# A change to a kernel

A Trainium2 kernel in raw Bass. Each change is traced through the code before it is run; then its result is given, and at the end why.

## The inputs

From the reference program:

~~~python
D_MODEL = 1024
BATCH = 1
SEQ = 1024
DEPTH = 1
DEC_BATCH = 8
DEC_SEQ = 1
PAST_LEN = 1024
PAGE_SIZE = 128
DIL_GROUPS = ((128, 1), (512, 4), (2048, 16))
N_GROUPS = len(DIL_GROUPS)
HEADS_PER_GROUP = 4
ATT_HEADS = N_GROUPS * HEADS_PER_GROUP
ATT_HEAD_DIM = 64
ATT_WIDTH = ATT_HEADS * ATT_HEAD_DIM
ATT_OUT_WIDTH = HEADS_PER_GROUP * ATT_HEAD_DIM
ALIBI_EXP = 8.0
DN_HEADS = 4
DN_HEAD_DIM = 128
DN_WIDTH = DN_HEADS * DN_HEAD_DIM
DN_CONV = 4
DN_CHUNK = 64
DT_MIN = 1e-3
DT_MAX = 1e-1
D_FF = 2816
FFN_CONV = 3
DEEPNORM_ALPHA = (2 * DEPTH) ** 0.25
DEEPNORM_BETA = (8 * DEPTH) ** -0.25
LN_EPS = 1e-5
RMS_EPS = 1e-6
OFF_DN_QKV = 3 * ATT_WIDTH
OFF_DN_Z = OFF_DN_QKV + 3 * DN_WIDTH
OFF_DN_BETA = OFF_DN_Z + DN_WIDTH
OFF_DN_A = OFF_DN_BETA + DN_HEADS
OFF_GATE = OFF_DN_A + DN_HEADS
IN_WIDTH = OFF_GATE + 2 * D_MODEL
kernel_name = 'hybrid_dilated_attn_gated_deltanet_convffn_deepnorm_step'
~~~

The reference program's inputs, by name, type and shape:

~~~text
x_prompt: float32 [1, 1024, 1024]
x_sample: float32 [8, 1, 1024]
cache_kv_w128: float32 [1, 8, 128, 2, 4, 64]
cache_kv_w512: float32 [1, 8, 512, 2, 4, 64]
cache_kv_w2048: float32 [1, 8, 1024, 2, 4, 64]
state_dn_conv: float32 [1, 8, 3, 1536]
state_dn_S: float32 [1, 8, 4, 128, 128]
state_ffn_conv: float32 [1, 8, 2, 2816]
w_in: float32 [1, 1024, 6408]
w_dn_conv: float32 [1, 4, 1536]
dn_a_log: float32 [1, 4]
dn_dt_bias: float32 [1, 4]
dn_onorm_w: float32 [1, 128]
w_att_out: float32 [1, 256, 1024]
w_dn_out: float32 [1, 512, 1024]
w_o: float32 [1, 1024, 1024]
ln1_g: float32 [1, 1024]
ln1_b: float32 [1, 1024]
w_up: float32 [1, 1024, 5632]
w_ffn_conv: float32 [1, 3, 2816]
b_ffn_conv: float32 [1, 2816]
w_down: float32 [1, 2816, 1024]
ln2_g: float32 [1, 1024]
ln2_b: float32 [1, 1024]
~~~

## The kernel

This version passes the check below. Parts that the changes do not touch are left out, as marked.

~~~python
import numpy as np
import concourse.bass as bass
from concourse import mybir
from contextlib import ExitStack
F32 = mybir.dt.float32
F32R = mybir.dt.float32r
ALU = mybir.AluOpType
ACT = mybir.ActivationFunctionType
AX = mybir.AxisListType
P = 128
D_MODEL, SEQ, SAMPLES = 1024, 1024, 8
D_FF = 2816
# ... lines 13 to 15 left out
DN_H, DN_D = 4, 128
TOK = SEQ + SAMPLES
THIRDS = 3
TW = TOK // THIRDS
# ... lines 20 to 51 left out
SPOTS, SPOT = 4, TW // 4
PAIRS = KT // 2
# ... lines 54 to 61 left out
def third(j):
    return slice(j * TW, (j + 1) * TW)
def build(nc, I, O):
    ctx = ExitStack()
    with ctx:
        def sem(name):
            return ctx.enter_context(nc.semaphore(name))
        def held(stack, name, shape, dt=F32):
            return stack.enter_context(nc.sbuf_tensor(name, shape, dt))
# ... lines 71 to 80 left out
        ident = cst[:, C_ID:C_ID + P]
# ... lines 82 to 160 left out
        late = ExitStack()
        with late:
            hh = held(late, "hh", [P, THIRDS, KT, TW], F32R)
            hl = held(late, "hl", [P, THIRDS, KT, TW], F32R)
            acc = held(late, "acc", [P, KT, TOK])
            ab = held(late, "ab", [P, 2 + TOK])
            cc = held(late, "cc", [P, TOK])
            gl = held(late, "gl", [P, TOK])
# ... lines 169 to 175 stand in the diff
            dwh = held(part, "dwh", [P, KT - 1, PIECES[-1] * P], F32R)
            dwl = held(part, "dwl", [P, KT - 1, PIECES[-1] * P], F32R)
            dws = held(part, "dws", [P, KT - 3, PIECES[-1] * P])
        U = ctx.enter_context(nc.psum_tensor("U", [P, 3, 512], F32))
        B34 = ctx.enter_context(nc.psum_tensor("B34", [P, 2, 512], F32))
        B56 = ctx.enter_context(nc.psum_tensor("B56", [P, 2, 512], F32))
# ... lines 182 to 202 left out
        small_step = sem("small_step")
        sample_rows = sem("sample_rows")
        samp_in, samp_pe, samp_act, samp_dve = sem("samp_in"), sem("samp_pe"), sem("samp_act"), sem("samp_dve")
        dcst_in, dn_in, z_in, att_in = sem("dcst_in"), sem("dn_in"), sem("z_in"), sem("att_in")
# ... lines 207 to 215 stand in the diff
        last_in = [sem(f"last_in{n}") for n in range(3)]
        ds_in, ds_pe, ds_act, ds_dve, ds_scaled, ds_prod, ds_new, ds_o = (
            sem(n) for n in ("ds_in", "ds_pe", "ds_act", "ds_dve", "ds_scaled", "ds_prod", "ds_new", "ds_o"))
        half_set = sem("half_set")
# ... lines 220 to 256 left out
        class Steps:
            def __init__(self, eng, s):
                self.eng, self.s, self.base, self.n = eng, s, 0, 0
            def item(self, index, per):
                self.base, self.n, self.per = index * per, 0, per
            def link(self, ins):
                self.n += 1
                ins.then_inc(self.s, 1)
                self.eng.wait_ge(self.s, self.base + self.n)
# ... lines 266 to 321 left out
        def tiles():
            u = U_GATE + EARLY
            for i, n in enumerate(BESIDE_TILE):
# ... lines 325 to 341 left out
            return tuple(h[:, f // 2 - 1].rearrange("p k t -> p (k t)")[:, c] for h in (hh, hl))
        def last_slices():
            for j in range(THIRDS):
# ... lines 345 to 350 stand in the diff
            for n in LAST_SUMS.get(s, (s - 1,)):
                SUMMED[n] = s
        def two(q):
            return slice(2 * q, 2 * q + 2)
        def ffn_tiles(eng, f0, n):
            if f0 == 0:
                yield from peeled(0, 2)
                yield from pairs(eng, 2, n - 2)
            else:
# ... lines 360 to 365 stand in the diff
            for n in PIECES:
                yield n, f0, u0, before
                f0, u0, before = f0 + n, u0 + 2 * n + KT, before + 3 * KT
        block = ctx.enter_context(nc.Block())
        @block.sync
        def _(sp):
# ... lines 372 to 454 left out
            def decays(t):
                sp.dma_start(ET[:].rearrange("p h q -> p (h q)"), g_scr[t:t + 1, :].to_broadcast([P, DN_H * P])).then_inc(
# ... lines 457 to 510 left out
            def x_of(f, n):
                sp.dma_start(acc[:, bass.ds(f, n), :], I["xT"][:, bass.ds(f, n), :]).then_inc(acc_in, 16)
# ... lines 513 to 543 left out
            for j in range(THIRDS):
                for q in range(PAIRS):
                    sp.wait_ge(ln_aff, (THIRDS + j) * PAIRS + q + 1)
                    sp.dma_start(O["y"][:, two(q), third(j)], acc[:, two(q), third(j)]).then_inc(y_stored, 16)
            sp.wait_ge(y_stored, 16 * THIRDS * PAIRS)
# ... lines 549 to 551 left out
        def _(pool):
            def low(u, par):
                pool.wait_ge(w_hi, u + 1)
                nc.gpsimd.tensor_tensor(wl[:, par, :], stage[:, par, :], wh[:, par, :].bitcast(F32),
                                        ALU.subtract).then_inc(w_lo, 1)
# ... lines 557 to 587 left out
            def root(ln, j):
                pool.wait_ge(ln_var, ln * THIRDS + j + 1)
                nc.gpsimd.tensor_tensor(lst[0:SPOT, j, 8:12], lst[0:SPOT, j, 4:8], mhalf[0:SPOT, 0:SPOTS], ALU.pow).then_inc(
                    ln_root, 1)
            def h_lows(j, q):
                pool.wait_ge(h_high, j * PAIRS + q + 1)
                nc.gpsimd.tensor_tensor(hl[:, j, two(q), :], acc[:, two(q), third(j)], hh[:, j, two(q), :].bitcast(F32),
                                        ALU.subtract).then_inc(h_low, 1)
# ... lines 596 to 598 left out
            for f in range(2, KT):
                a, b = mix_weights(f)
                pool.wait_ge(w_hi, U_MIX + f + 1)
                nc.gpsimd.tensor_tensor(b, stage[:, f % 2, :], a.bitcast(F32), ALU.subtract).then_inc(w_lo, 1)
            root(0, 0)
            root(0, 1)
            low(U_FFN, 0)
            low(U_FFN + 1, 1)
            for q in range(PAIRS):
# ... lines 608 to 610 left out
            root(0, 2)
# ... lines 612 to 614 left out
            for u, par, _ in pairs(pool, U_FFN + 3, U_LAST - U_FFN - 2):
                low(u, 1 - par)
            for u in range(U_LAST + 1, UNITS):
                n = u - U_LAST - 1
# ... lines 619 to 626 stand in the diff
                hi, lo = x or (xh, xl)
                for n, (k, xk) in enumerate(ks):
                    w = slice(k * P, (k + 1) * P)
                    for m, (a, b) in enumerate(((wh, hi), (wl, hi), (wh, lo))):
                        col = b[:, j, xk, :] if hi is hh else b[:, xk, third(j)]
# ... lines 632 to 643 left out
            ba_bank = (B34[0:16, 0, 0:TW], B34[0:16, 1, 0:TW], B56[0:16, 0, 0:TW])
            pe.wait_ge(wba_split, 2)
            for k in range(KT):
# ... lines 647 to 649 left out
                for j in range(THIRDS):
                    nc.tensor.matmul(ba_bank[j], wbr[:, k, :], xh[:, k, third(j)], start=first, stop=False)
                for j in range(THIRDS):
                    nc.tensor.matmul(U[:, j, 0:TW], wh[:, 0, w], xh[:, k, third(j)], start=first, stop=False)
                pe.wait_ge(w_lo, 1)
                for j in range(THIRDS):
                    nc.tensor.matmul(U[:, j, 0:TW], wl[:, 0, w], xh[:, k, third(j)], start=False, stop=False)
                pe.wait_ge(x_lo, k + 1)
                for j in range(THIRDS):
                    ins = nc.tensor.matmul(ba_bank[j], wbr[:, k, :], xl[:, k, third(j)], start=False, stop=last)
                if last:
                    ins.then_inc(ba_rows, 1)
                for j in range(THIRDS):
                    ins = nc.tensor.matmul(U[:, j, 0:TW], wh[:, 0, w], xl[:, k, third(j)], start=False, stop=last)
# ... lines 664 to 679 left out
            for b, par, g, n, prev, kind in blocks_of(pe):
# ... lines 681 to 696 left out
                for j in range(2):
                    ins = nc.tensor.transpose(B7[:, j * P:(j + 1) * P], v_st[:, j, :], ident)
# ... lines 699 to 703 left out
                for slot in range(HPG):
                    for part in range(parts):
                        c = ((slot % 2) * 2 + part) * P
                        ins = nc.tensor.transpose(B56[:, slot // 2, c:c + P], pb[:, slot, part, :], ident)
# ... lines 708 to 720 left out
            def quarter(u, par, j, c):
                if c == 0:
                    pe.wait_ge(taken, u * 3 + (j - 2))
                for m in range(4 * c, 4 * c + 4):
                    a, x = ((wh, xh), (wl, xh), (wh, xl))[m % 3]
                    k = m // 3
                    ins = nc.tensor.matmul(U[:, j, 0:TW], a[:, par, k * P:(k + 1) * P], x[:, k, third(j)],
# ... lines 728 to 824 left out
            for i, u, units in tiles():
# ... lines 826 to 866 left out
                for lv in range(LEVELS):
# ... lines 868 to 877 left out
                    elif lv == LEVELS - 2:
                        for h, n, r, c in quarter_blocks((0, 2)):
                            ins = nc.tensor.matmul(B56[QUARTER[n + 1], 1, c], Lo32[r, h, :], X[r, h, :], start=True,
                                                   stop=True)
                    else:
                        pe.wait_ge(xt_diag, i * 2 + 1)
                        for h in range(DN_H):
                            ins = nc.tensor.matmul(B56[HI, 1, h * HB:(h + 1) * HB], Loff[LO, h, :], Xw[LO, h, :],
# ... lines 886 to 891 left out
                    if lv == 5:
# ... lines 893 to 895 left out
                        for n in range(2):
                            ins = nc.tensor.transpose(B34[:, 0, n * P:(n + 1) * P], ao[:].rearrange(
                                "p h e -> p (h e)")[:, n * P:(n + 1) * P], ident)
# ... lines 899 to 905 left out
                    if lv < LEVELS - 2:
                        for h, n, r, c in quarter_blocks():
                            ins = nc.tensor.matmul(B56[r, 0, c], XTq[r, h, :], Y[r, h, :], start=True, stop=True)
# ... lines 909 to 911 left out
                    elif lv == LEVELS - 2:
                        for h, n, r, c in quarter_blocks((1,)):
                            ins = nc.tensor.matmul(B56[r, 0, c], XTq[r, h, :], Y[r, h, :], start=True, stop=True)
# ... lines 915 to 935 left out
            nc.tensor.matmul(B34[:, 1, 64:128], s64[0:64, 1, 0:1].to_broadcast([64, P]), ident[0:64, 0:64], start=True,
# ... lines 937 to 947 left out
            for n in range(8):
                h, b0 = n // 2, n % 2 * 4
                pe.wait_ge(ds_scaled, n + 1)
                bank = B56[:, n % 2, :]
                nc.tensor.matmul(bank, dcst[:, D_ONE:D_ONE + P], sdv[:, n % 2].rearrange("p i k -> p (i k)"),
                                 start=True, stop=False)
                for i in range(4):
                    col = h * SAMPLES + b0 + i
                    ins = nc.tensor.matmul(bank[:, i * P:(i + 1) * P], s64[:, 4, col:col + 1].to_broadcast([P, P]),
# ... lines 957 to 967 left out
            nc.tensor.matmul(B34[:, 1, 64:96], s64[0:32, 1, 1:2].to_broadcast([32, P]), ident[0:32, 0:32], start=True,
                             stop=True).then_inc(ds_pe, 1)
            beside.rest()
            dbank = (B34[:, 0, :], B34[:, 1, :], B56[:, 0, :])
# ... lines 972 to 980 left out
                    products(dbank[j][:, 0:TW], par, j, [(k, k) for k in range(2, 6)], (oh, ol)).then_inc(slice_done, 1)
            for f in range(2):
                branch(f, f, f == 0)
# ... lines 984 to 990 stand in the diff
                    for w in range(SPOTS):
                        a, c = j * TW + w * SPOT, 8 * j + n * SPOTS + w
# ... lines 993 to 1008 stand in the diff
                pe.wait_ge(w_lo, u + 1)
                products(U[:, j, 0:TW], par, j, ks, parts).then_inc(slice_done, 1)
            def last_later(u, n, before, last, count, read=None):
# ... lines 1012 to 1021 left out
            def mix_products(f, j, s, ks, first=True, last=True):
                a, b = mix_weights(f)
                for k in ks:
                    c = slice(k * P, (k + 1) * P)
                    for m, (w, x) in enumerate(((a, xh), (b, xh), (a, xl))):
                        ins = nc.tensor.matmul(U[:, s % 3, 0:TW], w[:, c], x[:, k, third(j)],
                                               start=first and k == ks[0] and m == 0, stop=last and k == ks[-1] and m == 2)
                return ins
            for f, j, s in mix_slices():
# ... lines 1031 to 1041 left out
                beside = {15: (ln_stats, 0), 16: (ln_stats, 1), 17: (ln_spread, 0), 18: (ln_spread, 1)}.get(s)
# ... lines 1043 to 1053 left out
            def first_tile():
                pe.wait_ge(w_lo, U_FFN + 1)
                for j in range(THIRDS):
# ... lines 1057 to 1060 left out
                    for q in range(PAIRS):
                        pe.wait_ge(h_low, j * PAIRS + q + 1)
                        ffn_slice(OPEN_A[j], 0, j, slice(2 * q, 2 * q + 2), q == 0, q == PAIRS - 1)
# ... lines 1064 to 1120 left out
        def _(act):
# ... lines 1122 to 1124 left out
            act.dma_start(bac[:], I["bac"].to_broadcast([P, 2, DN_H])).then_inc(consts_in, 16)
            def high(u, par):
                act.wait_ge(w_in[par], (u - par) * 8 + 16)
                after(act, slice_done, u * 3 - 3)
                nc.scalar.activation(wh[:, par, :], stage[:, par, :], ACT.Copy).then_inc(w_hi, 1)
            def take(u, j, dst):
                act.wait_ge(slice_done, u * 3 + (j + 1))
                nc.scalar.activation(dst, U[:, j, 0:TW], ACT.Copy).then_inc(taken, 1)
            act.wait_ge(wba_in, 16)
            nc.scalar.activation(wbr[:, :, 0:8], wba[:], ACT.Copy).then_inc(wba_split, 1)
            high(0, 0)
            for k in range(KT):
                act.wait_ge(x_in[k // 2], 16)
                nc.scalar.activation(xh[:, k, :], xraw[:, k, :], ACT.Copy).then_inc(x_hi, 1)
# ... lines 1139 to 1146 left out
            nc.scalar.activation(babuf[:, 2], babuf[:, 0], ACT.Tanh, scale=0.5).then_inc(ba_act, 1)
            nc.scalar.activation(babuf[:, 4], babuf[:, 3], ACT.Exp, scale=-1.0).then_inc(ba_act, 1)
# ... lines 1149 to 1152 left out
            for b, par, g, n, prev, kind in blocks_of(act):
# ... lines 1154 to 1166 left out
                nc.scalar.activation(vtok[:, par, :], B7[:, 0:256], ACT.Copy).then_inc(v_taken, 1)
# ... lines 1168 to 1183 left out
                nc.scalar.activation(dst, src, ACT.Copy).then_inc(pt_taken, 1)
# ... lines 1185 to 1188 left out
                if kind == "dn":
                    act.wait_ge(conv_step, f * CONV_STEPS + CONV_STEPS)
                    nc.scalar.activation(thb[:, 0:SEQ], cb[:, 0:SEQ], ACT.Tanh, scale=0.5).then_inc(conv_tanh, 1)
                elif kind == "z":
                    act.wait_ge(taken, u * 3 + 3)
                    nc.scalar.activation(thb[:], pre[:, par, 3:3 + TOK], ACT.Tanh, scale=0.5).then_inc(conv_tanh, 1)
                    if isinstance(b, int) and b == 2 * BLOCKS + 4:
                        act.wait_ge(conv_step, 12 * CONV_STEPS + SAMPLE_STEPS)
                        nc.scalar.activation(sacc[:, 1], sacc[:, 0], ACT.Tanh, scale=0.5).then_inc(sample_rows, 1)
            def start_unit(u, par):
                high(u + 1, 1 - par)
            def quarter(u, par, j, c):
                if c == 5:
# ... lines 1202 to 1204 left out
                    nc.scalar.activation(gth[:, par, third(j)], U[:, j, 0:TW], ACT.Tanh, scale=0.5).then_inc(taken, 1)
# ... lines 1206 to 1212 left out
            nc.scalar.activation(flat[:, 2048:2304], B7[0:SAMPLES, 0:256], ACT.Copy).then_inc(samp_act, 1)
            act.wait_ge(samp_act, 1)
            nc.scalar.activation(sq[:, :, 0, :], sq[:, :, 0, :], ACT.Copy, scale=HD ** -0.5).then_inc(samp_act, 1)
# ... lines 1216 to 1218 left out
            nc.scalar.activation(qb[:, 2, :], B34[:, 1, 0:256], ACT.Copy).then_inc(samp_act, 1)
# ... lines 1220 to 1229 left out
            nc.scalar.activation(oh[:, 0:2, SEQ:TOK], osp, ACT.Copy).then_inc(ao_high, 1)
# ... lines 1231 to 1236 left out
            nc.scalar.activation(onh[:], cst[:, C_ON:C_ON + 1], ACT.Copy, scale=0.5).then_inc(cf_act, 1)
            nc.scalar.activation(gT[:], B56[0:DN_H * TILES, 0, 0:P], ACT.Copy).then_inc(g_turned, 1)
# ... lines 1239 to 1245 left out
            def decayed_out(t):
                act.wait_ge(ks_done, t + 1)
                after(act, of_low, t)
                for h in range(DN_H):
                    ins = nc.scalar.activation(of[:, h, :], B34[:, 1, h * P:(h + 1) * P], ACT.Identity, bias=0.0,
                                               scale=cf[:, 1, t * DN_H + h:t * DN_H + h + 1])
                ins.then_inc(qs_taken, 1)
            def update_of(t):
                act.wait_ge(u_done, t + 1)
                nc.scalar.activation(us[:], B34[:, 0, :], ACT.Copy, scale=-1.0).then_inc(u_taken, 1)
# ... lines 1256 to 1258 left out
            def out_high(t):
                act.wait_ge(of_ready, t + 1)
                nc.scalar.activation(oh[:, 2:6, t * P:(t + 1) * P], of[:], ACT.Copy).then_inc(of_high, 1)
# ... lines 1262 to 1264 left out
            for i, u, units in tiles():
                beside = Beside(u, u % 2, units, quarter, start_unit)
                f_turn, f_keys, f_mask, f_x, f_level, f_scan = FILLS[units]
                if i < TILES:
                    act.wait_ge(front_done, i * 4 + 1)
                    nc.scalar.activation(sqk[:].rearrange("p h k -> p (h k)"), B7[:, :], ACT.Square, scale=0.5).then_inc(
# ... lines 1271 to 1284 left out
                nc.scalar.activation(sqq[:].rearrange("p h k -> p (h k)"), B56[:, 0, :], ACT.Square, scale=0.5).then_inc(
# ... lines 1286 to 1291 left out
                nc.scalar.activation(X[:], four(B56[:, 0, 0:4 * QB]), ACT.Copy).then_inc(x_taken, 1)
                beside.run(f_x)
                for lv in range(LEVELS):
                    act.wait_ge(y_done, i * LEVELS + (lv + 1))
                    if lv < LEVELS - 1:
                        nc.scalar.activation(Y[:], four(B56[:, 1, 0:4 * QB]), ACT.Copy).then_inc(y_taken, 1)
                    else:
                        nc.scalar.activation(Yw[HI], four(B56[HI, 1, 0:4 * HB]), ACT.Copy).then_inc(y_taken, 1)
                    if lv == LEVELS - 2:
# ... lines 1301 to 1303 left out
                        for n in range(2):
                            nc.scalar.activation(Xw[QUARTER[n], :, n * QB:(n + 1) * QB], X[QUARTER[n]], ACT.Copy)
                        for n in (2, 3):
                            ins = nc.scalar.activation(XTf[QUARTER[n], :, n * QB:(n + 1) * QB], XTq[QUARTER[n]], ACT.Copy)
                        ins.then_inc(xt_diag, 1)
                        for n in (0, 1):
                            ins = nc.scalar.activation(XTf[QUARTER[n], :, n * QB:(n + 1) * QB], XTq[QUARTER[n]], ACT.Copy)
# ... lines 1311 to 1324 left out
                nc.scalar.activation(oh[:, 0:2, i * P:(i + 1) * P], B34[:, 0, 0:256].rearrange(
                    "p (n k) -> p n k", n=2), ACT.Copy).then_inc(ao_high, 1)
# ... lines 1327 to 1333 left out
            nc.scalar.activation(s64[:, 0, :], sin[:, 0:8, :].rearrange("p h b -> p (h b)"), ACT.Square,
                                 scale=0.5).then_inc(ds_act, 1)
# ... lines 1336 to 1340 left out
            nc.scalar.activation(oh[:, 2:6, SEQ:TOK], sof[:], ACT.Copy).then_inc(of_high, 1)
            def merge_high(f):
                for j in range(THIRDS):
                    act.wait_ge(merged, f * 3 + (j + 1))
                    nc.scalar.activation(xh[:, bass.ds(f, 1), third(j)].squeeze(1), cc[:, third(j)], ACT.Copy,
                                         scale=0.5).then_inc(m_high, 1)
            for f, par, _ in pairs(act, 0, KT):
                high(f + (U_BRANCH + 1), 1 - par)
                merge_high(f)
            def square(f, j, s, count):
                act.wait_ge(used, count)
# ... lines 1352 to 1358 stand in the diff
                                               bias=cst[:, b + f:b + f + 1], scale=cst[:, g + f:g + f + 1])
                ins.then_inc(ln_aff, 1)
                if ln == 0:
                    act.wait_ge(ln_aff, j * PAIRS + q + 1)
                    act.wait_ge(slice_done, MIX_SLICE + 2 * KT + 4 + 2 * j)
                    nc.scalar.activation(hh[:, j, two(q), :], acc[:, two(q), third(j)], ACT.Copy).then_inc(h_high, 1)
            def mix_high(f):
                act.wait_ge(w_in[f % 2], (U_MIX + f - f % 2) * 8 + 16)
                nc.scalar.activation(mix_weights(f)[0], stage[:, f % 2, :], ACT.Copy).then_inc(w_hi, 1)
            def ffn_high(n):
                act.wait_ge(w_in[n], U_FFN * 8 + 16)
                act.wait_ge(slice_done, MIX_SLICE + 2 * KT + n + 1)
                nc.scalar.activation(wh[:, n, :], stage[:, n, :], ACT.Copy).then_inc(w_hi, 1)
# ... lines 1372 to 1374 left out
            for f, j, s in mix_slices():
# ... lines 1376 to 1380 left out
                for pair in MIX_AFFINE.get(s, ()):
                    affine(0, *pair)
            affine(0, 1, 3)
            def open_copy(j):
                act.wait_ge(slice_done, U_FFN * 3 + 2 * j + 1)
                nc.scalar.activation(ab[:, 2 + j * TW:2 + (j + 1) * TW], OPEN_A[j], ACT.Copy).then_inc(a_taken, 1)
            open_copy(0)
            for q in range(PAIRS - 1):
                affine(0, 2, q)
            open_copy(1)
            affine(0, 2, PAIRS - 1)
            open_copy(2)
            for n, f0, u0, before in pieces():
                for p, par, i in ffn_tiles(act, f0, n):
# ... lines 1395 to 1398 left out
                    for j in range(0 if opening(f0, p) else THIRDS):
                        act.wait_ge(slice_done, u * 3 + (j + 1))
                        nc.scalar.activation(ab[:, 2 + j * TW:2 + (j + 1) * TW], U[:, j, 0:TW], ACT.Copy).then_inc(
# ... lines 1402 to 1407 left out
                    for j in range(THIRDS):
                        act.wait_ge(f_prod, F * 3 + (THIRDS + j + 1))
                        nc.scalar.activation(xh[:, bass.ds(p, 1), third(j)].squeeze(1), cc[:, third(j)],
                                             ACT.Copy).then_inc(f_high, 1)
# ... lines 1412 to 1416 left out
            for u in range(U_LAST + 1, UNITS):
# ... lines 1418 to 1422 left out
                src = stage[:, u % 2, 0:PIECES[-1] * P] if n < 2 else dws[:, n - 2, :]
                nc.scalar.activation(dwh[:, n, :], src, ACT.Copy).then_inc(w_hi, 1)
            act.wait_ge(f_low, FT)
# ... lines 1426 to 1434 stand in the diff
        def _(dve):
            nc.vector.memset(pre[:, 0, 0:3], 0.0).then_inc(zeroed, 1)
            nc.vector.memset(pre[:, 1, 0:3], 0.0).then_inc(conv_out, 1)
# ... lines 1438 to 1440 left out
            nc.vector.tensor_tensor(wbr[:, :, 8:16], wba[:], wbr[:, :, 0:8].bitcast(F32), ALU.subtract).then_inc(
                wba_split, 1)
            for k in range(KT):
                dve.wait_ge(x_hi, k + 1)
                nc.vector.tensor_tensor(xl[:, k, :], xraw[:, k, :], xh[:, k, :].bitcast(F32),
                                        ALU.subtract).then_inc(x_lo, 1)
            dve.wait_ge(ba_rows, 1)
            for j in range(THIRDS):
                src = (B34[0:16, 0, 0:TW], B34[0:16, 1, 0:TW], B56[0:16, 0, 0:TW])[j]
                ins = nc.vector.tensor_copy(cb[0:16, third(j)], src)
# ... lines 1451 to 1461 left out
            st.link(nc.vector.tensor_tensor(babuf[:, 1], babuf[:, 1], bac[:, 1, :].unsqueeze(1).to_broadcast(
# ... lines 1463 to 1472 left out
            st.link(nc.vector.scalar_tensor_tensor(babuf[:, 1], babuf[:, 1], -1.0, bac[:, 0, :].unsqueeze(1)
                                                   .to_broadcast([P, 9, DN_H]), ALU.mult, ALU.mult))
# ... lines 1475 to 1479 left out
            def sample_conv():
                tap = lambda i: cst[:, C_DNW:C_FFW].rearrange("p (f i) -> p f i", i=4)[:, :, i].unsqueeze(2).to_broadcast(
# ... lines 1482 to 1487 left out
            for b, par, g, n, prev, kind in blocks_of(dve):
# ... lines 1489 to 1493 left out
                for dst, tile, scale in ((q_st[:], 0, HD ** -0.5), (k_st[:, par], 2, 1.0)):
                    ins = nc.vector.tensor_scalar(packed(dst, g), cols(qkv[:, t + tile:t + tile + 2, 0:SEQ], g, n),
                                                  scale, None, ALU.mult)
# ... lines 1497 to 1595 left out
            nc.vector.tensor_tensor(ol[:, 0:2, SEQ:TOK], B34[:, 1, 0:2 * SAMPLES].rearrange("p (n b) -> p n b", n=2),
                                    oh[:, 0:2, SEQ:TOK].bitcast(F32), ALU.subtract).then_inc(ao_low, 1)
# ... lines 1598 to 1600 left out
            nc.vector.tensor_tensor(cf[:, 3, 0:32], B7[:, 32:64], cf[:, 0, 0:32], ALU.subtract).then_inc(cf_dve, 1)
# ... lines 1602 to 1656 left out
            def residual(t):
# ... lines 1658 to 1660 left out
                nc.vector.tensor_tensor(heads4(us[:]), heads4(us[:]), vp[:, t % 2], ALU.subtract).then_inc(r_ready, 1)
# ... lines 1662 to 1681 left out
            def out_low(t):
                dve.wait_ge(of_high, t + 1)
                nc.vector.tensor_tensor(ol[:, 2:6, t * P:(t + 1) * P], of[:], oh[:, 2:6, t * P:(t + 1) * P].bitcast(F32),
                                        ALU.subtract).then_inc(of_low, 1)
            decay_rows(0)
            for i, _, _ in tiles():
# ... lines 1688 to 1705 left out
                for lv in range(LEVELS):
# ... lines 1707 to 1709 left out
                    if lv < LEVELS - 1:
                        dve.wait_ge(z_done, i * (LEVELS - 1) + (lv + 1))
                        if lv < LEVELS - 2:
                            nc.vector.tensor_tensor(X[:], X[:], four(B56[:, 0, 0:4 * QB]), ALU.add).then_inc(x_added, 1)
                        else:
                            r = QUARTER[1]
                            nc.vector.tensor_copy(Xw[r, :, 0:QB], four(B56[r, 0, 0:4 * QB])).then_inc(x_added, 1)
# ... lines 1717 to 1728 left out
                    if lv == 0:
# ... lines 1730 to 1735 left out
                        nc.vector.tensor_tensor(amx[:, 1:4, :], abuf[:, :, :, 65], amx[:, 0, :].unsqueeze(1)
                                                .to_broadcast([P, 3, 4]), ALU.subtract).then_inc(ae_ready, 1)
# ... lines 1738 to 1740 left out
                    if lv == 2:
                        dve.wait_ge(ae_exp, i + 1)
                        w3 = amx[:, 1:4, :].unsqueeze(3).to_broadcast([P, 3, 4, 65])
# ... lines 1744 to 1748 left out
                    if lv == 3:
# ... lines 1750 to 1754 left out
                        nc.vector.tensor_tensor(ao[:], abuf[:, 0, :, 0:64], amx[:, 4, :].unsqueeze(2).to_broadcast(
# ... lines 1756 to 1761 left out
                nc.vector.tensor_tensor(ol[:, 0:2, i * P:(i + 1) * P], B34[:, 0, 0:256].rearrange(
                    "p (n k) -> p n k", n=2), oh[:, 0:2, i * P:(i + 1) * P].bitcast(F32), ALU.subtract).then_inc(ao_low, 1)
# ... lines 1764 to 1766 left out
            by_b = lambda ap: ap.unsqueeze(1).to_broadcast([SAMPLES, SAMPLES, DN_H])
            eye8 = ident[0:SAMPLES, 0:SAMPLES].unsqueeze(2).to_broadcast([SAMPLES, SAMPLES, DN_H])
# ... lines 1769 to 1783 left out
            across = lambda ap: ap.unsqueeze(2).to_broadcast([P, 4, P])
# ... lines 1785 to 1788 left out
            def decayed(n):
# ... lines 1790 to 1792 left out
                nc.vector.tensor_tensor(sdv[:, n % 2], same(ident), by(5, 0), ALU.mult).then_inc(ds_scaled, 1)
            decayed(0)
            for n in range(8):
# ... lines 1796 to 1799 left out
                st.link(nc.vector.tensor_tensor(sdv[:, n % 2], heads4(B56[:, n % 2, :]), by(4, 32), ALU.mult))
# ... lines 1801 to 1812 left out
            nc.vector.tensor_tensor(ol[:, 2:6, SEQ:TOK], sof[:], oh[:, 2:6, SEQ:TOK].bitcast(F32),
                                    ALU.subtract).then_inc(of_low, 1)
            dbank = (B34[:, 0, :], B34[:, 1, :], B56[:, 0, :])
            dve.wait_ge(state_stored, 16 * (1 + DN_H))
            dve.wait_ge(of_low, TILES + 1)
            for f, par, i in pairs(dve, 0, KT):
                dve.wait_ge(gates_in[par], (f - par) * 8 + 16)
                after(dve, m_low, f * 3)
                for j in range(THIRDS):
                    dve.wait_ge(slice_done, (f + U_BRANCH) * 3 + (j + 1))
                    nc.vector.scalar_tensor_tensor(cc[:, third(j)], gates[:, par, 0, third(j)], 1.0,
                                                   U[:, j, 0:TW], ALU.add, ALU.mult)
                    dve.wait_ge(merged, f * 3 + j)
                    nc.vector.scalar_tensor_tensor(mt, gates[:, par, 1, third(j)], 1.0,
                                                   dbank[j][:, 0:TW], ALU.add, ALU.mult).then_inc(used, 1)
                    dve.wait_ge(used, f * 3 + (j + 1))
                    nc.vector.tensor_tensor(cc[:, third(j)], cc[:, third(j)], mt, ALU.add).then_inc(merged, 1)
                for j in range(THIRDS):
                    dve.wait_ge(m_high, f * 3 + (j + 1))
                    x = (slice(None), bass.ds(f, 1), third(j))
# ... lines 1833 to 1839 stand in the diff
                dve.wait_ge(used, count)
                a, t, p = acc[:, f, third(j)], total[:, third(j)], power[:, third(j)]
                ls.link(nc.vector.tensor_tensor(t, acc[:, 0, third(j)] if f == 1 else t, a, ALU.add))
                dve.wait_ge(ln_sq, squares)
                ins = nc.vector.tensor_tensor(p, p, ab[:, s % 3 * TW:(s % 3 + 1) * TW], ALU.add)
                if f == KT - 1:
                    ins.then_inc(ln_sum, 1)
                else:
# ... lines 1848 to 1867 stand in the diff
                if s in (15, 16):
                    ln_moments(0, s - 15)
# ... lines 1870 to 1884 stand in the diff
            dve.wait_ge(fstate_in, 16)
            dve.wait_ge(f_zero, 1)
            for n, f0, u0, before in pieces():
                for p, par, i in ffn_tiles(dve, f0, n):
# ... lines 1889 to 1907 left out
                    for j in range(THIRDS):
                        dve.wait_ge(slice_done, u * 3 + (2 * j + 2 if opening(f0, p) else 3 + j + 1))
                        g = OPEN_B[j] if opening(f0, p) else U[:, j, 0:TW]
                        nc.vector.tensor_tensor(cc[:, third(j)], gl[:, third(j)], g, ALU.mult).then_inc(f_prod, 1)
                    dve.wait_ge(f_high, F * 3 + 3)
                    x = (slice(None), bass.ds(p, 1), slice(None))
                    nc.vector.tensor_tensor(xl[x].squeeze(1), cc[:], xh[x].squeeze(1).bitcast(F32),
                                            ALU.subtract).then_inc(f_low, 1)
                if f0 + n == FT:
                    break
                for f, par, i in pairs(dve, 0, KT):
                    for j in range(THIRDS):
                        dve.wait_ge(slice_done, (f + (u0 + 2 * n)) * 3 + (j + 1))
                        a = acc[:, bass.ds(f, 1), third(j)].squeeze(1)
                        nc.vector.scalar_tensor_tensor(a, a, ALPHA if f0 == 0 else 1.0, U[:, j, 0:TW], ALU.mult,
                                                       ALU.add).then_inc(used, 1)
                dve.wait_ge(used, before + 3 * KT)
            for j, f, s in last_slices():
                dve.wait_ge(slice_done, 3 * U_LAST + s + 1)
# ... lines 1927 to 1934 stand in the diff
                for pair in LAST_PAIRS.get(s, ()):
# ... lines 1936 to 1944 stand in the diff
    out = {}
    xs = np.concatenate([g("x_prompt")[0], g("x_sample")[:, 0]], 0)
    out["xT"] = np.ascontiguousarray(xs.T.reshape(KT, P, TOK).transpose(1, 0, 2))
# ... lines 1948 to 1963 left out
    for i in range(KT):
        put(win, 0, KT, OFF_GATE + i * P)
        put(win, 0, KT, OFF_GATE + D_MODEL + i * P)
# ... lines 1967 to 1991 left out
    cst[:, C_INV] = 1.0 / D_MODEL
# ... lines 1993 to 2000 left out
    for grp, (win_, d) in enumerate(DIL):
# ... lines 2002 to 2011 left out
    for grp, name in enumerate(("cache_kv_w128", "cache_kv_w512", "cache_kv_w2048")):
# ... lines 2013 to 2038 left out
def gather(r):
    y = r["y"].transpose(2, 1, 0).reshape(TOK, D_MODEL)
# ... lines 2041 to 2059 left out
    ins = {name[3:]: nc.dram_tensor(name, a.shape, mybir.dt.from_np(a.dtype), kind="ExternalInput").ap()
           for name, a in arrays.items()}
# ... lines 2062 to 2066 left out
~~~

## The check

Each version is built for the chip and then run in the instruction-level simulator with its race detector on. The run must end, and the outputs must be finite and agree with the reference within bounds. A version can fail by a data race, a semaphore race, a deadlock, NaN or inf, wrong values, a read of memory that it has not written, or a refusal by the build. The simulator fills memory that was never written with NaN and refuses most reads of bytes that still belong to an earlier tile. The race detector takes semaphore waits and drains, with what follows from them, as order. Queue order serves between TensorE's matmuls and transposes, except in the row-tile case below; on another engine it does not order a compute instruction's write after an earlier compute instruction's read, whatever the distance. It also counts as data races, when nothing orders them, two engines on one PSUM bank and 32-partition quadrant, reads included; two matmuls from different row tiles of one tiling mode into one bank and quadrant; and two Pool instructions in which different Q7 cores both read or both write the same 16 partitions, the cores being counted from each operand's start partition. A wait on an engine's compute instruction covers its earlier compute instructions. Most reads of SBUF or PSUM bytes last written under another tensor's name are refused, padding included.

## Change 1, to the kernel above

~~~diff
--- before.py
+++ after.py
@@ -169,7 +169,8 @@
             fstate = held(late, "fstate", [P, FT, SAMPLES, 2])
             ftails = held(late, "ftails", [P, FT, 10])
             fs_pad = held(late, "fs_pad", [P, 1])
-            lst = held(late, "lst", [P, THIRDS, 16])
+            lst = held(late, "lst", [P, THIRDS, 12])
+            inv = held(late, "inv", [P, P])
             mt = ab[:, 0:TW]
             total, power = cc, gl
         with ExitStack() as part:
@@ -207,9 +208,9 @@
         used = sem("used")
         gates_in = [sem("gates_in0"), sem("gates_in1")]
         merged, m_high, m_low, acc_in = sem("merged"), sem("m_high"), sem("m_low"), sem("acc_in")
-        ln_sq, ln_sum, ln_stat, ln_var, ln_root, ln_mean, ln_wide, ln_cent, ln_aff, h_high, h_low, ln_step = (
+        ln_sq, ln_sum, ln_stat, ln_var, ln_root, ln_mean, ln_wide, ln_cent, ln_aff, h_high, h_low, ln_step, ln_pool, pool_step, ln_copied = (
             sem(n) for n in ("ln_sq", "ln_sum", "ln_stat", "ln_var", "ln_root", "ln_mean", "ln_wide", "ln_cent", "ln_aff",
-                             "h_high", "h_low", "ln_step"))
+                             "h_high", "h_low", "ln_step", "ln_pool", "pool_step", "ln_copied"))
         fstate_in, f_zero, a_taken, f_step, f_gelu, f_prod, f_high, f_low = (
             sem(n) for n in ("fstate_in", "f_zero", "a_taken", "f_step", "f_gelu", "f_prod", "f_high", "f_low"))
         y_stored, ftail_stored = sem("y_stored"), sem("ftail_stored")
@@ -345,6 +346,9 @@
                 for f in range(KT):
                     yield j, f, j * KT + f
         LAST_PAIRS = {13: ((0, 0),), 14: ((0, 1),), 16: ((0, 2), (0, 3)), 19: ((1, 0),), 20: ((1, 1),), 21: ((1, 2),)}
+        LAST_AFFINE = {14: ((0, 0),), 15: ((0, 1),), 17: ((0, 2), (0, 3)), 20: ((1, 0),), 21: ((1, 1),), 22: ((1, 2),)}
+        POOL_PAIRS = ((2, 3),)
+        LN_CENTRED = (PAIRS, THIRDS * PAIRS + PAIRS)
         LAST_SUMS = {5: (0, 1), 6: (2, 3), 7: (4, 5), 8: (6, 7), 15: (14, 15), 16: (), 22: (21, 22), 23: (23,)}
         SUMMED = {}
         for s in range(5, 3 * KT):
@@ -360,6 +364,7 @@
                 yield from pairs(eng, 0, n)
         def opening(f0, p):
             return f0 == 0 and isinstance(p, int) and p == 0
+        LN_BANKS = ((B34[:, 0, :], B34[:, 1, :]), (B56[:, 0, :], B56[:, 1, :]), (B34[:, 0, :], B34[:, 1, :]))
         OPEN_A, OPEN_B = (U[:, 0, 0:TW], U[:, 2, 0:TW], U[:, 0, 0:TW]), (U[:, 1, 0:TW], B7[:, 0:TW], U[:, 2, 0:TW])
         def pieces():
             f0, u0, before = 0, U_FFN, 3 * (U_FFN - U_BRANCH)
@@ -619,8 +624,19 @@
                 pool.wait_ge(w_hi, u + 1)
                 src = stage[:, u % 2, 0:PIECES[-1] * P] if n < 2 else dws[:, n - 2, :]
                 nc.gpsimd.tensor_tensor(dwl[:, n, :], src, dwh[:, n, :].bitcast(F32), ALU.subtract).then_inc(w_lo, 1)
-            for j in range(THIRDS):
-                root(1, j)
+            def centre(n):
+                j, q = POOL_PAIRS[n]
+                a = acc[:, two(q), third(j)]
+                mean, scale = (x[:, third(j)].unsqueeze(1).to_broadcast([P, 2, TW]) for x in (total, power))
+                pool.wait_ge(ln_copied, 1)
+                nc.gpsimd.tensor_tensor(a, a, mean, ALU.subtract).then_inc(pool_step, 1)
+                pool.wait_ge(pool_step, n + 1)
+                pool.wait_ge(ln_copied, 2)
+                nc.gpsimd.tensor_tensor(a, a, scale, ALU.mult).then_inc(ln_pool, 1)
+            root(1, 0)
+            root(1, 1)
+            root(1, 2)
+            centre(0)
         @block.tensor
         def _(pe):
             def products(dst, par, j, ks, x=None, first=True, last=True):
@@ -984,7 +1000,7 @@
             for f, par, _ in pairs(pe, 2, KT - 2):
                 branch(f, par, False)
             pe.wait_ge(m_low, 3 * KT - 3)
-            spread = ((B34[:, 0, :], B34[:, 1, :]), (B56[:, 0, :], B56[:, 1, :]), (B34[:, 0, :], B34[:, 1, :]))
+            spread = LN_BANKS
             def ln_stats(ln, j):
                 pe.wait_ge(ln_sum, ln * THIRDS + j + 1)
                 for n, src in enumerate((total, power)):
@@ -993,16 +1009,15 @@
                         ins = nc.tensor.matmul(B7[0:SPOT, c:c + 1], src[:, a:a + SPOT], cst[:, C_INV:C_INV + 1],
                                                start=True, stop=True)
                 ins.then_inc(ln_stat, 1)
+                if j == 2:
+                    pe.wait_ge(ln_cent, LN_CENTRED[ln])
+                nc.tensor.matmul(spread[j][0][:, 0:TW], inv[:], total[:, third(j)], start=True, stop=True).then_inc(ln_mean, 1)
             def ln_spread(ln, j):
-                if j == 2:
-                    pe.wait_ge(ln_cent, ln * THIRDS * PAIRS + PAIRS)
-                for n, ready in enumerate((ln_root, ln_mean)):
-                    pe.wait_ge(ready, ln * THIRDS + j + 1)
-                    for w in range(SPOTS):
-                        c = 8 + n * SPOTS + w
-                        ins = nc.tensor.matmul(spread[j][n][:, w * SPOT:(w + 1) * SPOT],
-                                               lst[0:SPOT, j, c:c + 1].to_broadcast([SPOT, P]), ident[0:SPOT, 0:SPOT],
-                                               start=True, stop=True)
+                pe.wait_ge(ln_root, ln * THIRDS + j + 1)
+                for w in range(SPOTS):
+                    ins = nc.tensor.matmul(spread[j][1][:, w * SPOT:(w + 1) * SPOT],
+                                           lst[0:SPOT, j, 8 + w:9 + w].to_broadcast([SPOT, P]), ident[0:SPOT, 0:SPOT],
+                                           start=True, stop=True)
                 ins.then_inc(ln_wide, 1)
             def from_used(u, par, j, n, parts, ks):
                 pe.wait_ge(used, n)
@@ -1352,7 +1367,10 @@
                 dst = power[:, third(j)] if f == 0 else ab[:, s % 3 * TW:(s % 3 + 1) * TW]
                 nc.scalar.activation(dst, acc[:, f, third(j)], ACT.Square).then_inc(ln_sq, 1)
             def affine(ln, j, q):
-                act.wait_ge(ln_cent, (ln * THIRDS + j) * PAIRS + q + 1)
+                if ln == 1 and (j, q) in POOL_PAIRS:
+                    act.wait_ge(ln_pool, POOL_PAIRS.index((j, q)) + 1)
+                else:
+                    act.wait_ge(ln_cent, (ln * THIRDS + j) * PAIRS + q + 1)
                 for f in (2 * q, 2 * q + 1):
                     g, b = (C_G1, C_B1) if ln == 0 else (C_G2, C_B2)
                     ins = nc.scalar.activation(acc[:, f, third(j)], acc[:, f, third(j)], ACT.Identity,
@@ -1426,9 +1444,12 @@
             for j, f, s in last_slices():
                 n = s if f < 4 else max(s, SUMMED[s - 3] + 1)
                 square(f, j, s, LAST_USED - 3 * KT + n + 1)
-                for pair in LAST_PAIRS.get(s - 1, ()):
+                for pair in LAST_AFFINE.get(s, ()):
                     affine(1, *pair)
             affine(1, 1, PAIRS - 1)
+            for n, ready in ((0, ln_mean), (1, ln_wide)):
+                act.wait_ge(ready, 2 * THIRDS)
+                nc.scalar.activation((total, power)[n][:, third(2)], LN_BANKS[2][n][:, 0:TW], ACT.Copy).then_inc(ln_copied, 1)
             for q in range(PAIRS):
                 affine(1, 2, q)
         @block.vector
@@ -1833,7 +1854,7 @@
                     nc.vector.scalar_tensor_tensor(xl[x].squeeze(1), cc[:, third(j)], 0.5, xh[x].squeeze(1).bitcast(F32),
                                                    ALU.mult, ALU.subtract).then_inc(m_low, 1)
             ls = Steps(dve, ln_step)
-            spread = ((B34[:, 0, :], B34[:, 1, :]), (B56[:, 0, :], B56[:, 1, :]), (B34[:, 0, :], B34[:, 1, :]))
+            spread = LN_BANKS
             def ln_sums(f, j, s, count, squares):
                 if f == 0:
                     return
@@ -1848,20 +1869,24 @@
                     ls.link(ins)
             def ln_moments(ln, j):
                 dve.wait_ge(ln_stat, ln * THIRDS + j + 1)
-                mean, var, scratch = lst[0:SPOT, j, 0:4], lst[0:SPOT, j, 4:8], lst[0:SPOT, j, 12:16]
+                mean, var, scratch = lst[0:SPOT, j, 0:4], lst[0:SPOT, j, 4:8], lst[0:SPOT, j, 8:12]
                 ls.link(nc.vector.tensor_copy(lst[0:SPOT, j, 0:8], B7[0:SPOT, 8 * j:8 * j + 8]))
                 ls.link(nc.vector.tensor_tensor(scratch, mean, mean, ALU.mult))
                 nc.vector.scalar_tensor_tensor(var, var, LN_EPS, scratch, ALU.add, ALU.subtract).then_inc(ln_var, 1)
-            def ln_means(ln, j):
-                dve.wait_ge(ln_root, ln * THIRDS + j + 1)
-                nc.vector.tensor_tensor(lst[0:SPOT, j, 12:16], lst[0:SPOT, j, 0:4], lst[0:SPOT, j, 8:12],
-                                        ALU.mult).then_inc(ln_mean, 1)
-            def ln_centre(ln, j, q):
+            def spread_of(ln, j, n):
+                return spread[j][n][:, 0:TW].unsqueeze(1).to_broadcast([P, 2, TW])
+            def ln_shift(ln, j, q):
+                dve.wait_ge(ln_mean, ln * THIRDS + j + 1)
+                a = acc[:, two(q), third(j)]
+                ls.link(nc.vector.tensor_tensor(a, a, spread_of(ln, j, 0), ALU.subtract))
+            def ln_scale(ln, j, q):
                 dve.wait_ge(ln_wide, ln * THIRDS + j + 1)
                 a = acc[:, two(q), third(j)]
-                r, m = (bank[:, 0:TW].unsqueeze(1).to_broadcast([P, 2, TW]) for bank in spread[j])
-                ls.link(nc.vector.tensor_tensor(a, a, r, ALU.mult))
-                nc.vector.tensor_tensor(a, a, m, ALU.subtract).then_inc(ln_cent, 1)
+                nc.vector.tensor_tensor(a, a, spread_of(ln, j, 1), ALU.mult).then_inc(ln_cent, 1)
+            def ln_centre(ln, j, q):
+                ln_shift(ln, j, q)
+                ln_scale(ln, j, q)
+            nc.vector.memset(inv[:], 1.0 / D_MODEL)
             dve.wait_ge(acc_in, 16 * (KT - 1))
             for f, j, s in mix_slices():
                 dve.wait_ge(slice_done, MIX_SLICE + s + 1)
@@ -1870,15 +1895,12 @@
                 a = acc[:, f, third(j)]
                 nc.vector.scalar_tensor_tensor(a, a, ALPHA, U[:, s % 3, 0:TW], ALU.mult, ALU.add).then_inc(used, 1)
                 ln_sums(f, j, s, MIX_USED + s + 1, s + 1)
-                if s in (15, 16):
-                    ln_means(0, s - 15)
                 for pair in MIX_PAIRS.get(s, ()):
                     ln_centre(0, *pair)
             ln_moments(0, 2)
             ln_centre(0, 1, 3)
             nc.vector.memset(ab[:, 0:2], 0.0).then_inc(f_zero, 1)
             nc.vector.memset(fs_pad[:], 0.0).then_inc(f_prod, THIRDS)
-            ln_means(0, 2)
             for q in range(PAIRS):
                 ln_centre(0, 2, q)
             fs = Steps(dve, f_step)
@@ -1927,8 +1949,6 @@
                 a = acc[:, f, third(j)]
                 if s in (10, 17):
                     ln_moments(1, s // 16)
-                if s in (11, 18):
-                    ln_means(1, s // 16)
                 nc.vector.tensor_tensor(a, a, U[:, s % 3, 0:TW], ALU.add).then_inc(used, 1)
                 for n in LAST_SUMS.get(s, (s - 1,) if s > 5 else ()):
                     ln_sums(n % KT, n // KT, n, LAST_USED - 3 * KT + n + 1, THIRDS * KT + n + 1)
@@ -1936,9 +1956,10 @@
                     ln_centre(1, *pair)
             ln_centre(1, 1, PAIRS - 1)
             ln_moments(1, 2)
-            ln_means(1, 2)
-            for q in range(PAIRS):
-                ln_centre(1, 2, q)
+            for q in range(PAIRS - 1):
+                ln_shift(1, 2, q)
+            for q in range(PAIRS - 1):
+                ln_scale(1, 2, q)
 def layout(x):
     f = np.float32
     g = lambda n: np.asarray(x[n])
~~~

### Trace

1. The diff, hunk by hunk.
 - `lst` shrinks from 16 to 12 columns; `inv` [P, P] is new in SBUF.
 - Semaphores `ln_pool`, `pool_step`, `ln_copied` are added.
 - `LAST_AFFINE`, `POOL_PAIRS`, `LN_CENTRED` and `LN_BANKS` are added as tables.
 - Pool: `root(1, 0..2)`, then `centre(0)`, on `acc`, `total`, `power`.
 - PE: `ln_stats` adds a matmul of `inv` with `total` into `spread[j][0]` and increments `ln_mean`; `ln_spread` writes only `spread[j][1]`.
 - ACT: `affine` waits on `ln_pool` for pair (2, 3); two copies from `LN_BANKS[2]` to `total` and `power` increment `ln_copied`.
 - DVE: `scratch` moves to columns 8:12, `ln_means` goes, `ln_centre` splits into shift and scale, `inv` gets a memset, and pair (2, 3) of ln 1 is dropped.

2. Numbers: TOK = 1032, TW = 344, SPOT = 86. KT is 1024/128 = 8, so PAIRS = 4. Each `B34[:, n, :]` holds 512 fp32, one 2 KiB bank.

3. Is the mean right? `inv` holds 1/1024 in every cell, and `total[:, third(j)]` holds the sum over the eight feature tiles. The product has 128 × 344 outputs, each the mean of a token on every partition. Then `a - mean` times the root equals the earlier `a*r - mean*r`. A 344-column output fits one bank, and both operands are fp32. The arithmetic closes.

4. Who writes `inv` before PE reads it? `nc.vector.memset(inv[:], 1.0 / D_MODEL)` has no increment. PE waits `ln_sum >= ln * THIRDS + j + 1`, and DVE raises `ln_sum` at f = 7 through a later instruction. A wait on an engine's compute instruction covers its earlier compute instructions, so the first read is ordered. The allocation before `late` is left out, so what shares the bytes of `inv` cannot be settled here.

5. Does `scratch` in columns 8:12 collide with the root? DVE writes it and reads it in the instruction that increments `ln_var`. Pool waits `ln_var` before `root` writes 8:12. For ln 1, DVE has already waited `ln_wide` in `ln_scale(0, ...)`, so PE's reads of the old root are finished. Closed.

6. Are banks free at the earlier mean matmul? In the mix, `ln_stats(0, 0)` stands at s = 15 and writes `B34[:, 0]`. DVE's `dbank` reads precede its increment of `ln_sum`, which PE awaits. For j = 2 PE waits `ln_cent` at 4, or 12 + 4 = 16 in ln 1; both mean that third 0 is centred by DVE, whose reads of both `B34` banks are therefore over. `ln_spread(ln, 2)` no longer has that wait, but its bank follows the wait placed in `ln_stats(ln, 2)` on the same engine. For ln 1, the `ln_sum` waits come after all ln 0 centring on DVE. Closed.

7. Can the moved `ln_cent` wait lock the engines? `ins.then_inc(ln_stat, 1)` belongs to matmuls before the wait, so `ln_moments(ln, 2)` can run. Third 0's centring needs `ln_wide` for j = 0, which PE raises earlier, at s = 17. In ln 1, DVE centres (0, 2) and (0, 3) at s = 16, before the sums of third 2. The exact PE placement is left out; the printed lines show no cycle.

8. `affine` counts. DVE centres (0, 0) at s = 13 and ACT takes it at 14; (0, 1) is 14 then 15, the two of s = 16 come at 17, and (1, 0), (1, 1), (1, 2) at 20, 21, 22. `affine(1, 1, 3)` waits 4·4 + 4 = 20. For third 2, q = 0..2 wait 21, 22, 23, which equal 12 + 8 + 3 DVE increments. Pair 3 waits `ln_pool` at 1, which `centre(0)` raises. Counts match.

9. Pool's new accesses. `centre(0)` reads `total` after `ln_copied` 1 and `power` after 2. It writes `acc` tiles 6 and 7 of third 2. ACT's squares precede its copies, and DVE's sums precede `ln_sum` 6, then PE, then `ln_mean` 6, on which ACT waits. `pool_step` orders the two Pool instructions. No operand is in PSUM, which the Trainium skill forbids to this engine. Closed.

10. ACT's overwrite of `total` and `power`. `ready` must reach 2·3 = 6. `ln_mean` 6 is raised by the matmul that reads `total[:, third(2)]`; `ln_wide` 6 comes after the `power` reads on PE. These SBUF writes are ordered.

11. What about the PSUM side of the same copies? The code is `nc.scalar.activation((total, power)[n][:, third(2)], LN_BANKS[2][n][:, 0:TW], ACT.Copy)`. With n = 0 ACT reads `B34[:, 0, 0:344]` on 128 partitions. DVE's `ln_shift(1, 2, q)` does `dve.wait_ge(ln_mean, ln * THIRDS + j + 1)`, that is 3 + 3 = 6, and reads `spread[2][0]`, which is also `B34[:, 0, 0:344]`. Both engines are released by the same increment.

12. Is either held back behind the other? ACT arrives after `affine(1, 1, 3)`, ordered only after DVE's `ln_cent` 20, which DVE raises before `ln_moments(1, 2)` and before every `ln_shift(1, 2, ...)`. DVE's next waits are its own `ln_step`, `ln_stat` and `ln_mean`; none names `ln_copied` or an ACT result of this stage. `ln_copied` is awaited by Pool alone. ACT's first wait that could follow the shifts, `ln_cent` 21 in `affine(1, 2, 0)`, comes after both copies. So three DVE reads and one ACT read of bank `B34[:, 0]`, on all four quadrants, are unordered.

13. The same holds for n = 1: ACT waits `ln_wide` 6, and `ln_scale(1, 2, q)` waits `ln_wide` 6, both on `B34[:, 1]`. The PSUM page of the Trainium skill says that any two different engines on one bank and quadrant at once collide, ScalarE read against VectorE read included. The check counts reads too.

14. Weighing: the arithmetic, counts, SBUF orders and wait cycles close on the printed lines. The ACT and DVE reads of `B34` lack any ordering wait on every schedule, and their shared release makes overlap likely. The `inv` memory and the semaphore total remain unseen but are small. The forecast is a data race reported as a PSUM bank conflict, first on `B34[:, 0]`.

Verdict before the run: it fails with a data race (chance of passing: 4 in 100).

### Result

The version failed with a data race.

~~~text
PsumBankConflict: PSUM bank conflict (core 0): Activation READ(B34) and the earlier DVE READ(B34) both use PSUM bank 3, partitions 0-31, and nothing orders them: the earlier instruction is DVE instruction #1566 and engine Activation is only synchronized with DVE instructions through #1562.
Prior Instruction I-16513 : DVE TensorTensor wait:S[ln_mean]>=6 out=[dt.float32@acc_set+688:[[8256, 128], [1032, 2], [1, 344]]] in=[dt.float32@acc_set+688:[[8256, 128], [1032, 2], [1, 344]], dt.float32@B34_set:[[1024, 128], [0, 2], [1, 344]]] op=AluOpType.subtract  update:S[ln_step]++1
Current Instruction I-12862 : ACT Activation wait:S[ln_mean]>=6 out=[dt.float32@cc_set+688:[[1032, 128], [1, 344]]] in=[dt.float32@B34_set:[[1024, 128], [1, 344]], 0, 1, 0] func=ActivationFunctionType.Copy  update:S[ln_copied]++1
~~~

## Trying a fix

Steps 11 to 13 found this: the ACT copy and DVE shift in the message both wait `ln_mean` 6 and read `B34[:, 0]`, bank 3; `B34[:, 1]` repeats it. DVE must await `ln_copied` 1 before shifting and 2 before scaling; Pool's release by ACT stays unchanged.

~~~diff
--- before.py
+++ after.py
@@ -1957,6 +1957,8 @@
             ln_centre(1, 1, PAIRS - 1)
             ln_moments(1, 2)
+            dve.wait_ge(ln_copied, 1)
             for q in range(PAIRS - 1):
                 ln_shift(1, 2, q)
+            dve.wait_ge(ln_copied, 2)
             for q in range(PAIRS - 1):
                 ln_scale(1, 2, q)
~~~

Each DVE read of the two banks now follows the ACT copy of that bank. The new risk is a cycle, but ACT reaches the copies through `ln_cent` 20, `ln_mean` 6 and `ln_wide` 6, which need only DVE work issued before these waits, `ln_moments(1, 2)` included. No count changes. A later fault around `centre(0)` could still have been hidden, though its SBUF orders close, so passing is likely. Chance of passing: 90 in 100.

The patched version passed the check.

The run confirms that the fault is gone for the check; the patched version was not run on a chip. The patch cures: it keeps Pool's `centre(0)` and gives up the overlap of each ACT copy with DVE's reads of that bank. "DVE must await" is too strong: ACT waiting behind DVE would also supply an order. "Each DVE read of the two banks" holds only for third 2 of the second norm. Neither wait was tested alone. The argument against a cycle also rested on the left-out lines where the PE calls stand; that the run ended closes this for the check.

## Why change 1 failed

The deciding rule is the check's: two engines on one PSUM bank and 32-partition quadrant count as a race where nothing orders them, reads included, so an order behind the PE write is not enough. Before the change DVE alone read the `spread` banks of third 2 in the second norm.

A chip would be harmed if the reads overlap: the PSUM page of the Trainium skill reports ScalarE read with VectorE read raising `PSUM_COLLISION`, with colliding readers mostly getting wrong data.

The trace in hindsight. The forecast was right, and steps 11 and 12 decided it: one bank, one wait value, and no wait from one reader to the other. Step 12's limit, `ln_cent` 20, fits the message's #1562: three instructions of `ln_moments(1, 2)` lie between it and the first shift, #1566. Steps 4 and 7 rest on left-out lines: what shares the bytes of `inv`, and where the PE calls of the second norm stand. The patched version keeps `inv`, the mean matmul and the `LN_CENTRED` wait and passed, so both doubts close for the check, as does step 14's about the semaphore total. The second pairing, step 13's `B34[:, 1]`, is not named by the message, and no run showed it by itself. Pool's `centre`, which step 9 closed on paper, ran to its end in the patched version.

To carry over. When work moves to another engine through a copy out of PSUM, check whether the engine that keeps the rest of the work uses the same bank and quadrant with no order between the two engines, whether one increment releases both or not; two reads of one bank and quadrant by different engines need an order between the readers as well as behind the writer.
